# A change to a kernel

A Trainium2 kernel in raw Bass. Each change is traced through the code before it is run; then its result is given, and at the end why.

## The inputs

From the reference program:

~~~python
D_MODEL = 1024
BATCH = 1
SEQ = 512
DEPTH = 2
DEC_BATCH = 1
DEC_SEQ = 32
PAST_LEN = 128
CHUNK = 64
N_EVEN = (DEPTH + 1) // 2
N_ODD = DEPTH // 2
ALPHA = (2 * DEPTH) ** 0.25
BETA = (8 * DEPTH) ** -0.25
LN_EPS = 1e-5
D_MIX = D_MODEL
GLA_HEADS = 4
GLA_DV = D_MIX // 2 // GLA_HEADS
GLA_DK = GLA_DV // 2
GLA_GATE_RANK = 16
GLA_GATE_TAU = 16.0
POOL_GROUPS = 4
POOL_WIDTH = D_MIX // 2
POOL_CH = POOL_WIDTH // POOL_GROUPS
POOL_WINDOWS = (2, 4, 8, 16)
POOL_HIST = 15
D_IN_EVEN = 2 * GLA_HEADS * GLA_DK + 2 * GLA_HEADS * GLA_DV + GLA_GATE_RANK + POOL_WIDTH
MLA_HEADS = 8
MLA_NOPE = 64
MLA_ROPE = 32
MLA_V = 64
MLA_Q_RANK = 256
MLA_KV_RANK = 128
ROPE_THETA = 10000.0
ATTN_Q_BLOCK = 128
MLA_SCALE = (MLA_NOPE + MLA_ROPE) ** -0.5
GMLP_GROUPS = 4
GMLP_WIDTH = D_MIX - MLA_HEADS * MLA_V
GMLP_CH = GMLP_WIDTH // GMLP_GROUPS
GMLP_CHUNK = 128
D_IN_ODD = MLA_Q_RANK + MLA_KV_RANK + MLA_ROPE + 2 * GMLP_WIDTH
N_GROUPS = 4
EXPERTS_PER_GROUP = 8
TOP_K = 2
~~~

The reference program's inputs, by name, type and shape:

~~~text
x_prompt: float32 [1, 512, 1024]
x_sample: float32 [1, 32, 1024]
state_gla: float32 [1, 1, 4, 64, 128]
state_pool: float32 [1, 1, 15, 512]
cache_mla_ckv: float32 [1, 1, 128, 128]
cache_mla_kpe: float32 [1, 1, 128, 32]
w_in_even: float32 [1, 1024, 2064]
w_gate_up: float32 [1, 16, 256]
b_gate: float32 [1, 256]
gla_norm_g: float32 [1, 128]
pool_w: float32 [1, 4, 128, 128]
pool_scale: float32 [1, 512]
w_out_even: float32 [1, 1024, 1024]
w_in_odd: float32 [1, 1024, 1440]
mla_q_norm_g: float32 [1, 256]
mla_w_uq: float32 [1, 256, 768]
mla_kv_norm_g: float32 [1, 128]
mla_w_uk: float32 [1, 128, 512]
mla_w_uv: float32 [1, 128, 512]
gmlp_norm_g: float32 [1, 512]
gmlp_norm_b: float32 [1, 512]
gmlp_ws: float32 [1, 4, 128, 128]
gmlp_bs: float32 [1, 4, 128]
w_out_odd: float32 [1, 1024, 1024]
ln_mix_g: float32 [2, 1024]
ln_mix_b: float32 [2, 1024]
router_group_w: float32 [2, 1024, 4]
router_group_b: float32 [2, 4]
router_expert_w: float32 [2, 1024, 32]
router_expert_b: float32 [2, 32]
expert_w1: float32 [2, 32, 1024, 256]
expert_w3: float32 [2, 32, 1024, 256]
expert_w2: float32 [2, 32, 256, 1024]
ln_ffn_g: float32 [2, 1024]
ln_ffn_b: float32 [2, 1024]
~~~

## The kernel

This version passes the check below. Parts that the changes do not touch are left out, as marked.

~~~python
import concourse.bass as bass
from concourse import mybir
from contextlib import ExitStack
import numpy as np
F32 = mybir.dt.float32
I32 = mybir.dt.int32
U32 = mybir.dt.uint32
ALU = mybir.AluOpType
ACT = mybir.ActivationFunctionType
AX = mybir.AxisListType
P = 128
DM = 1024
KT = DM // P
SEQ, DEC, PAST = 512, 32, 128
TOK = SEQ + DEC
ROWS = [128, 128, 128, 128, 32]
NT = len(ROWS)
# ... lines 18 to 35 left out
GH, GK, GV, GR = 4, 64, 128, 16
# ... lines 37 to 40 left out
def constant_table():
# ... lines 42 to 58 left out
    for w in (2, 4, 8, 16):
# ... lines 60 to 63 left out
        before = (i[:, None] - P) > (i[None, :] - w)
        put(c, f"before{w}", before / w)
        put(c, f"history{w}", ((np.arange(15)[:, None] - 15) > (np.arange(DEC)[None, :] - w)) / w)
    put(c, "causal", ((i[:, None] <= i[None, :]) & (chunk[:, None] == chunk[None, :])) * 1.0)
    inv = (10000.0 ** (-np.arange(16, dtype=np.float32) * 2.0 / 32)).astype(np.float32)
    pos = np.concatenate([np.arange(SEQ), PAST + np.arange(DEC)])
# ... lines 70 to 94 left out
class Stage(ExitStack):
# ... lines 96 to 98 left out
    def sb(self, name, shape, dt=F32):
        return self.enter_context(self.nc.sbuf_tensor(self.prefix + name, shape, dt))
    def sem(self, name):
        self.sems.append(self.nc.alloc_semaphore(self.prefix + "s_" + name))
        return self.sems[-1]
# ... lines 104 to 111 left out
        self.sem, self.n = sem, 0
# ... lines 113 to 116 left out
class Norm:
    def __init__(self, nc, sb, sem, name, ring=2, by_act=False):
# ... lines 119 to 156 left out
    def scalar(self, act, t, n, src=None):
        A, i = self.nc.scalar, t % self.ring
        act.wait_ge(self.var, t + 1)
        A.activation(self.rstd[0:n, i:i + 1], self.ve[0:n, i:i + 1], ACT.Sqrt).then_inc(self.root, 1)
        if self.by_act and t < NT - 1:
            act.wait_ge(self.root, t + 1)
            A.activation(self.shift[0:n, i:i + 1], self.neg[0:n, i:i + 1], ACT.Copy, scale=self.rstd[0:n, i:i + 1]).then_inc(self.shifted, 1)
# ... lines 164 to 183 left out
        self.S, self.layer, self.more = S, layer, None
# ... lines 185 to 209 left out
class Logits:
    FIRST = 2 * (Weights.W13 + Weights.W2)
    def __init__(self, nc, S, W, order, banks):
        self.nc, self.S, self.W, self.order, self.banks = nc, S, W, order, banks
# ... lines 214 to 232 left out
    def turn(self, pe, i):
        t = self.order[i]
        n = ROWS[t]
        for h in range(2):
# ... lines 237 to 239 left out
            for q in range(4):
                k = 4 * h + q
                mm = self.nc.tensor.transpose(self.S.bank[self.banks[m % 4]][:, q * P:q * P + n], self.S.x_tok[0:n, t, k * P:(k + 1) * P], self.S.ident("ident")[0:n, 0:n])
            mm.then_inc(self.turned, 1)
    def copy(self, act, i):
        n = ROWS[self.order[i]]
        for h in range(2):
# ... lines 247 to 250 left out
            self.nc.scalar.activation(self.ring[:, i % 2, 4 * h:4 * h + 4, 0:n], self.S.bank[self.banks[m % 4]][:].rearrange("p (k n) -> p k n", k=4)[:, :, 0:n],
                                      ACT.Copy).then_inc(self.copied, 1)
# ... lines 253 to 262 left out
def out_products(T, lower, upper, t, catT, wo, rows):
    n = ROWS[t]
    if t < 4:
        for h, bank in enumerate((lower, upper)):
            for k in rows:
                mm = T.matmul(bank[0:n, :], catT[:, k, 0:n], wo[:, k, h * HALF:(h + 1) * HALF], start=(k == 4), stop=(k == 3))
    else:
        for k in rows:
            for q in range(4):
                mm = T.matmul(lower[DEC * q:DEC * (q + 1), 0:256], catT[:, k, 0:n], wo[:, k, q * 256:(q + 1) * 256], start=(k == 4), stop=(k == 3))
    return mm
def residual(V, lower, upper, t, x_tok, s):
    n = ROWS[t]
    parts = [(lower[0:n, :], HALF), (upper[0:n, :], HALF)] if t < 4 else [(lower[DEC * q:DEC * (q + 1), 0:256], 256) for q in range(4)]
    for i, (y, width) in enumerate(parts):
        cols = slice(i * width, (i + 1) * width)
        ins = V.scalar_tensor_tensor(s[0:n, cols], x_tok[0:n, t, cols], ALPHA, y, ALU.mult, ALU.add)
# ... lines 280 to 309 left out
def out_half(T, lower, upper, t, catT, wo, rows):
    n = ROWS[t]
    if t < 4:
        for h, bank in enumerate((lower, upper)):
            for k in rows:
                mm = T.matmul(bank[0:n, :], catT[:, k, 0:n], wo[:, k, h * HALF:(h + 1) * HALF], start=(k == 4), stop=(k == 3))
    else:
        for k in rows:
            for q in range(4):
                mm = T.matmul(lower[DEC * q:DEC * (q + 1), 0:256], catT[:, k, 0:n], wo[:, k, q * 256:(q + 1) * 256], start=(k == 4), stop=(k == 3))
    return mm
def even_mixer(nc, S, W):
    bank, x_tok, ident = S.bank, S.x_tok, S.ident("ident")
    QK = 2 * GH * GK
    VW = GH * GV
    COLS = [0, QK, QK + VW, QK + 2 * VW + GR]
    GCOL = QK + 2 * VW
    ORDER = [0, 4, 1, 2, 3]
    PLACE = [ORDER.index(t) for t in range(NT)]
    NCH = [1 if t == 4 else 2 for t in ORDER]
    CDONE = [sum(NCH[:j]) for j in range(NT + 1)]
    OUT_BANKS = [(2, 3), (0, 1), (2, 3), (0, 1), (2, 3)]
    R = W.logits = Logits(nc, S, W, ORDERS[0], [0, 1, 4, 5])
    with Stage(nc, "m0_") as ctx:
        sb, sem = ctx.sb, ctx.sem
        C = Constants(nc, ctx, S, "even", "m0_const")
        w = [S.shared[:, c * KT * 512:(c + 1) * KT * 512].rearrange("p (k n) -> p k n", k=KT) for c in range(4)]
        wg = sb("wg", [P, KT, 32])
        wo = sb("wo", [P, KT, DM])
        xT = sb("xT", [P, KT, TOK])
        wgu = sb("wgu", [P, GH * GK])
        place_one = sb("place_one", [1, 32])
        one_row = sb("one_row", [1, TOK // 2])
        pw = sb("pw", [P, 4, P])
        pscale = sb("pscale", [P, 4])
        gn = sb("gn", [P, 1])
        state = sb("state", [P, 2, 2, GV])
        state_s = sb("state_s", [P, 2, 2, GV])
        qk = sb("qk", [P, 3, QK])
        v = sb("v", [P, 3, VW])
        r = sb("r", [P, 3, VW])
        xp = sb("xp", [P, 4, 512])
        hist = xp[0:15, 3, :]
        la = sb("la", [P, NT, 256])
        bT = sb("bT", [P, 2, P])
        dm_ = sb("dmid", [P, 2, P])
        de = sb("dend", [P, 2, P])
        e1 = sb("e1", [P, 4, 2, P])
        q1 = sb("q1", [P, 2, 2, P])
        k1, k2 = e1[:, 1, :, :], e1[:, 2, :, :]
        gT = e1[:].rearrange("p a m n -> p (a m n)")[:, 0:TOK]
        q2 = sb("q2", [P, 2, P])
        k2t = sb("k2t", [P, 256])
        sT = sb("sT", [P, GH, P])
        ssq = sb("ssq", [P, GH])
        rs, rh, rq = sb("rs", [P, GH]), sb("rh", [P, GH]), sb("rq", [P, GH])
        co = sb("co", [P, VW])
        er = co
        mixT = sb("mixT", [P, 4, P])
        sq = mixT
# ... lines 370 to 376 stand in the diff
        p_in, in_sb = sem("p_in"), sem("in_sb")
        p_z, a_gate, d_la, p_b, d_d, a_exp, d_q, p_s, d_s = (sem(x) for x in ("p_z", "a_gate", "d_la", "p_b", "d_d", "a_exp", "d_q", "p_s", "d_s"))
        p_k2, a_k2, p_mix, a_mix, p_pool, a_pool = (sem(x) for x in ("p_k2", "a_k2", "p_mix", "a_mix", "p_pool", "a_pool"))
        p_sps, p_oc, d_st, a_sq, a_er, d_o, p_c, a_c = (sem(x) for x in ("p_sps", "p_oc", "d_st", "a_sq", "a_er", "d_o", "p_c", "a_c"))
        p_y, d_y, d_zero, d_gn, d_one = sem("p_y"), sem("d_y"), sem("d_zero"), sem("d_gn"), sem("d_one")
        dch, ach = Chain(sem("d_chain")), Chain(sem("a_chain"))
        block = ctx.enter_context(nc.Block(no_gpsimd_drain=True))
        D = S.d
# ... lines 385 to 396 stand in the diff
            sp.wait_ge(p_in, 4 * NT)
            R.load(sp)
            W.load_first(sp, range(2))
            for j, dst in ((1, S.o["gla_state_sample"]), (4, S.o["gla_state_prompt"])):
                sp.wait_ge(d_st, CDONE[j + 1])
                src = state_s if j == 1 else state
                for h in range(2):
                    sp.dma_start(dst[0, 0].rearrange("(m h) k v -> h k m v", h=2)[h], src[64 * h:64 * h + 64, :, h, :]).then_inc(S.out_done, 16)
            for j, t in enumerate(ORDER):
                sp.wait_ge(ln.done, j + 1)
                n = ROWS[t]
                sp.dma_start(S.x_rows.rearrange("(t h) c -> t (h c)", h=2)[t * P:t * P + n, :], x_tok[0:n, t, :]).then_inc(S.x_stored, 16)
            sp.wait_ge(S.out_done, 64)
        @block.scalar
        def _(act):
# ... lines 412 to 421 stand in the diff
            act.dma_start(gn[:], D["gla_norm_g"][0:1, :].rearrange("o p -> p o")).then_inc(small, 16)
            act.dma_start(hist, D["state_pool"][0, 0]).then_inc(small, 16)
# ... lines 424 to 434 stand in the diff
            ins.then_inc(a_g, 1)
            act.wait_ge(p_z, 1)
            for q in range(2):
                ins = A.activation(la[:, 2 * q:2 * q + 2, :].rearrange("p t n -> p (t n)"), bank[6 + q][:], ACT.Abs)
            alink(ins)
            ins = A.activation(la[0:DEC, 4, :], bank[5][0:DEC, 0:256], ACT.Abs)
            alink(ins)
            A.activation(la[:, 0:4, :], la[:, 0:4, :], ACT.Exp, scale=-1.0)
            alink(A.activation(la[0:DEC, 4, :], la[0:DEC, 4, :], ACT.Exp, scale=-1.0))
            A.activation(la[:, 0:4, :], la[:, 0:4, :], ACT.Ln, bias=1.0)
            A.activation(la[0:DEC, 4, :], la[0:DEC, 4, :], ACT.Ln, bias=1.0).then_inc(a_gate, 1)
            act.dma_start(ln.g[:], D["ln_mix_g"][0:1, :].to_broadcast([P, DM])).then_inc(ln_in, 16)
            act.dma_start(ln.b[:], D["ln_mix_b"][0:1, :].to_broadcast([P, DM])).then_inc(ln_in, 16)
            def evacuate(j, c):
                n = ROWS[ORDER[j]]
                act.wait_ge(p_in, 4 * j + c + 1)
                if j >= 3:
                    if c == 0:
                        act.wait_ge(p_b, j - 2)
                    elif c == 1:
                        act.wait_ge(p_sps, j - 2)
                    elif c == 2:
                        act.wait_ge(d_o, j - 2)
                dst = (qk[0:n, j % 3, :], v[0:n, j % 3, :], r[0:n, j % 3, :], xp[0:n, j % 4, :])[c]
                src = bank[c % 2][0:n, :] if j != 1 else bank[0][DEC * c:DEC * (c + 1), :]
                A.activation(dst, src, ACT.Copy).then_inc(in_sb, 1)
            for j in range(2):
                for c in range(4):
                    evacuate(j, c)
            act.wait_ge(d_gn, 1)
            for j, t in enumerate(ORDER):
                n = ROWS[t]
                ahead = j + 2 if j + 2 < NT else None
                act.wait_ge(d_d, j + 1)
                if j >= 1:
                    act.wait_ge(d_st, CDONE[j])
                    act.wait_ge(p_k2, j)
                A.activation(e1[:, 0, :, 0:n], dm_[:, :, 0:n], ACT.Exp)
                A.activation(e1[:, 1, :, 0:n], dm_[:, :, 0:n], ACT.Exp, scale=-1.0)
                A.activation(e1[:, 2, :, 0:n], de[:, :, 0:n], ACT.Exp)
                A.activation(e1[:, 3, :, 0:n], bT[:, :, 0:n], ACT.Exp).then_inc(a_exp, 1)
                if ahead:
                    evacuate(ahead, 0)
                act.wait_ge(in_sb, 4 * j + 3)
                if j >= 1:
                    act.wait_ge(p_c, j)
                A.activation(er[0:n, :], r[0:n, j % 3, :], ACT.Tanh, scale=0.5).then_inc(a_er, 1)
                act.wait_ge(p_k2, j + 1)
                A.activation(k2t[0:n, :], bank[4][0:n, 0:256], ACT.Copy).then_inc(a_k2, 1)
                if ahead:
                    evacuate(ahead, 1)
                act.wait_ge(p_mix, j + 1)
                if j >= 1:
                    act.wait_ge(a_sq, j)
                A.activation(mixT[:, :, 0:n], bank[6][:].rearrange("p (g n) -> p g n", g=4)[:, :, 0:n], ACT.Copy).then_inc(a_mix, 1)
                if ahead:
                    evacuate(ahead, 2)
                act.wait_ge(p_pool, j + 1)
                for g in range(4):
                    ins = A.activation(cat(j)[:, 4 + g, :], bank[6][:, g * P:g * P + n], ACT.Copy, scale=pscale[:, g:g + 1])
                ins.then_inc(a_pool, 1)
# ... lines 496 to 502 left out
                A.activation(cat(j)[:, 0:4, :], bank[6][:].rearrange("p (g n) -> p g n", g=4)[:, :, 0:n], ACT.Copy, scale=gn[:, 0:1]).then_inc(a_c, 1)
# ... lines 504 to 506 left out
        def _(dve):
# ... lines 508 to 510 left out
            V.memset(wg[:], 0.0).then_inc(d_zero, 1)
            V.memset(wgu[:], 0.0).then_inc(d_zero, 1)
            link(V.memset(place_one[:], 0.0))
            V.memset(place_one[0:1, GR:GR + 1], 1.0)
            V.memset(one_row[:], 1.0).then_inc(d_one, 1)
            V.memset(state[:], 0.0).then_inc(d_zero, 1)
            V.memset(state_s[:], 0.0).then_inc(d_zero, 1)
# ... lines 518 to 523 left out
            V.scalar_tensor_tensor(la[0:DEC, 4, :], bank[5][0:DEC, 0:256], 0.0, la[0:DEC, 4, :], ALU.min, ALU.subtract).then_inc(d_la, 1)
            dve.wait_ge(small, 112)
            V.tensor_scalar(gn[:], gn[:], 0.5, None, ALU.mult).then_inc(d_gn, 1)
            def output(j):
# ... lines 528 to 531 left out
                link(residual(V, lower, upper, t, x_tok, x_tok[:, t, :]))
                dve.sem_inc(d_y, 1)
                ln.statistics(dve, j, n, x_tok[:, t, :])
                if j == 0:
                    dve.wait_ge(ln_in, 32)
                ln.finish(dve, j, n, x_tok[:, t, :], x_tok[:, t, :])
            for j, t in enumerate(ORDER):
                n = ROWS[t]
                nch, w_ = NCH[j], min(64, n)
                st = state if t < 4 else state_s
                dve.wait_ge(p_b, j + 1)
                if j >= 1:
                    dve.wait_ge(a_exp, j)
                link(V.tensor_copy(bT[:, :, 0:n], bank[4][:, 256:512].rearrange("p (m n) -> p m n", m=2)[:, :, 0:n]))
                for m in range(2):
                    b4 = bT[:, m, 0:n].rearrange("p (c i) -> p c i", i=w_)
                    V.tensor_tensor(dm_[:, m, 0:n].rearrange("p (c i) -> p c i", i=w_), b4, b4[:, :, w_ // 2 - 1:w_ // 2].to_broadcast([P, nch, w_]), ALU.subtract)
                    ins = V.tensor_tensor(de[:, m, 0:n].rearrange("p (c i) -> p c i", i=w_), b4[:, :, w_ - 1:w_].to_broadcast([P, nch, w_]), b4, ALU.subtract)
                link(ins)
                V.tensor_scalar(dm_[:, :, 0:n], dm_[:, :, 0:n], 80.0, -80.0, ALU.min, ALU.max).then_inc(d_d, 1)
                dve.wait_ge(a_exp, j + 1)
                z5 = bank[5][:].rearrange("p (m n) -> p m n", m=4)
                if j >= 1:
                    dve.wait_ge(p_oc, CDONE[j])
                for h in range(2):
                    hs = slice(64 * h, 64 * h + 64)
                    V.scalar_tensor_tensor(q1[hs, :, h, 0:n], z5[hs, 0:2, 0:n], GK ** -0.5, e1[hs, 0, :, 0:n], ALU.mult, ALU.mult)
                V.tensor_tensor(k1[:, :, 0:n], z5[:, 2:4, 0:n], e1[:, 1, :, 0:n], ALU.mult)
                V.tensor_tensor(k2[:, :, 0:n], z5[:, 2:4, 0:n], e1[:, 2, :, 0:n], ALU.mult)
                link(V.scalar_tensor_tensor(q2[:, :, 0:n], z5[:, 0:2, 0:n], GK ** -0.5, e1[:, 3, :, 0:n], ALU.mult, ALU.mult))
                dve.sem_inc(d_q, 1)
                dve.wait_ge(p_s, j + 1)
                for h in range(GH):
                    ins = V.copy_predicated(sT[0:n, h, 0:n], C("causal")[0:n, 0:n].bitcast(U32), bank[6][0:n, h * P:h * P + n])
                ins.then_inc(d_s, 1)
                dve.wait_ge(a_er, j + 1)
                link(V.scalar_tensor_tensor(r[0:n, j % 3, :], er[0:n, :], 1.0, r[0:n, j % 3, :], ALU.add, ALU.mult))
                if j >= 3:
                    output(2 * j - 6)
                for c in range(nch):
                    dve.wait_ge(p_sps, j + 1)
                    dve.wait_ge(p_oc, CDONE[j] + c + 1)
                    for m in range(2):
                        for h in range(2):
                            hs = slice(64 * h, 64 * h + 64)
                            ins = V.scalar_tensor_tensor(st[hs, m, h, :], st[hs, m, h, :], e1[hs, 3, m, c * 64 + w_ - 1:c * 64 + w_],
                                                         bank[5 - c][hs, (2 * m + h) * P:(2 * m + h + 1) * P], ALU.mult, ALU.add)
                    link(ins)
                    dve.sem_inc(d_st, 1)
                dve.wait_ge(a_sq, j + 1)
                inverse_root(V, link, rs[0:n, :], rh[0:n, :], rq[0:n, :], ssq[0:n, :])
                for h in range(GH):
                    hs = slice(h * GV, (h + 1) * GV)
                    ins = V.scalar_tensor_tensor(co[0:n, hs], bank[7][0:n, hs], rs[0:n, h:h + 1], r[0:n, j % 3, hs], ALU.mult, ALU.mult)
                ins.then_inc(d_o, 1)
                if j >= 3:
                    output(2 * j - 5)
            output(4)
        @block.gpsimd
        def _(pool):
            for j, dst in ((1, S.o["pool_state_sample"]), (4, S.o["pool_state_prompt"])):
                n = ROWS[ORDER[j]]
                pool.wait_ge(in_sb, 4 * j + 4)
                pool.dma_start(dst[0, 0], xp[n - 15:n, j % 4, :]).then_inc(S.out_pool, 16)
            pool.wait_ge(S.out_pool, 32)
        @block.tensor
        def _(pe):
# ... lines 599 to 606 stand in the diff
                        pe.wait_ge(a_xT, i - 3)
                    for q in range(4):
                        k = 4 * h + q
                        mm = T.transpose(bank[i % 4][:, q * P:q * P + n], x_tok[0:n, t, k * P:(k + 1) * P], ident[0:n, 0:n])
                    mm.then_inc(p_xT, 1)
            pe.wait_ge(a_xT, 2 * NT)
            pe.wait_ge(g_in, 16)
            pe.wait_ge(d_one, 1)
            for h in range(2):
                for k in range(KT):
                    q = k % 4
                    mm = T.matmul(bank[4 + h][32 * q:32 * q + 32, 0:272], wg[:, k, :], xT[:, k, h * 272:(h + 1) * 272], start=(k < 4), stop=(k >= 4 and q > 0))
                mm = T.matmul(bank[4 + h][0:32, 0:272], place_one[:], one_row[:], start=False, stop=True)
            mm.then_inc(p_g, 1)
            def project(j, c):
                t = ORDER[j]
                n = ROWS[t]
                if j == 0:
                    pe.wait_ge(w_in[c], 16)
                    if c >= 2:
                        pe.wait_ge(in_sb, c - 1)
                if j == 1:
                    pe.wait_ge(in_sb, 3)
                    for k in range(KT):
                        for g in range(4):
                            mm = T.matmul(bank[0][DEC * g:DEC * (g + 1), :], xT[:, k, t * P:t * P + n], w[g][:, k, :], start=(k == 0), stop=(k == KT - 1))
                    mm.then_inc(p_in, 4)
                    return
                if j >= 2:
                    pe.wait_ge(in_sb, max(8, 4 * j + c - 1))
                for k in range(KT):
                    mm = T.matmul(bank[c % 2][0:n, :], xT[:, k, t * P:t * P + n], w[c][:, k, :], start=(k == 0), stop=(k == KT - 1))
                mm.then_inc(p_in, 1)
            def out_pool(j):
                lower, upper = (bank[i] for i in OUT_BANKS[j])
                pe.wait_ge(a_pool, j + 1)
                pe.wait_ge(wo_in, 16)
                if j == 1:
                    pe.wait_ge(in_sb, 4 * NT)
                if j >= 2:
                    pe.wait_ge(d_y, j - 1)
                out_half(T, lower, upper, ORDER[j], cat(j), wo, range(4, 8))
            def out_heads(j):
                lower, upper = (bank[i] for i in OUT_BANKS[j])
                pe.wait_ge(a_c, j + 1)
                out_half(T, lower, upper, ORDER[j], cat(j), wo, range(0, 4)).then_inc(p_y, 1)
            def between(j, i):
                if j + 2 < NT:
                    project(j + 2, i)
                elif j == 3:
                    if i == 0:
                        out_pool(0)
                    elif i == 1:
                        out_heads(0)
                    elif i == 2:
                        out_pool(1)
                        out_heads(1)
                    else:
                        out_pool(2)
                else:
# ... lines 667 to 675 left out
            pe.wait_ge(up_in, 80)
# ... lines 677 to 684 left out
            pe.wait_ge(small, 112)
            for j, t in enumerate(ORDER):
# ... lines 687 to 721 left out
                def carried(c):
                    if j == 0 and c == 0:
                        pe.wait_ge(d_zero, 3)
# ... lines 725 to 732 left out
                for g, win in enumerate((2, 4, 8, 16)):
                    now = C(f"first{win}" if t == 0 else f"window{win}")[0:n, 0:n]
                    parts = [(xp[0:n, j % 4, g * P:(g + 1) * P], now)]
                    if 0 < t < 4:
                        parts.append((xp[:, PLACE[t - 1] % 4, g * P:(g + 1) * P], C(f"before{win}")))
                    elif t == 4:
                        parts.append((hist[:, g * P:(g + 1) * P], C(f"history{win}")[0:15, :]))
# ... lines 740 to 765 left out
def odd_mixer(nc, S, W):
    bank, x_tok, ident, D = S.bank, S.x_tok, S.ident("ident"), S.d
    KEYS = SEQ + PAST + DEC
    FIRST, FW = [0, AW, AW + MW], [AW, MW, MW]
    KPOS = [0, 128, 256, 384, SEQ + PAST]
    with Stage(nc, "m1_") as ctx:
# ... lines 772 to 776 left out
        with Stage(nc, "m1w_") as wc, ExitStack() as inner:
            w = [S.shared[:, KT * FIRST[c]:KT * (FIRST[c] + FW[c])].rearrange("p (k n) -> p k n", k=KT) for c in range(3)]
            at = KT * (FIRST[2] + FW[2])
            xT = S.shared[:, at:at + KT * TOK].rearrange("p (k n) -> p k n", k=KT)
# ... lines 781 to 819 left out
            small, g_zero = sem("small"), sem("g_zero")
# ... lines 821 to 825 left out
            p_k, a_k, p_val, d_val, d_zero = sem("p_k"), sem("a_k"), sem("p_val"), sem("d_val"), sem("d_zero")
# ... lines 827 to 830 left out
            def _(sp):
                win = D["w_in_odd"][0].rearrange("(k p) n -> p k n", p=P)
# ... lines 833 to 837 left out
                def load_w(c):
                    sp.dma_start(w[c], win[:, :, FIRST[c]:FIRST[c] + FW[c]]).then_inc(w_in[c], 16)
# ... lines 840 to 844 left out
                sp.dma_start(fg[:], D["ln_ffn_g"][0:1, :].to_broadcast([P, DM])).then_inc(ln_w, 16)
                sp.dma_start(fb[:], D["ln_ffn_b"][0:1, :].to_broadcast([P, DM])).then_inc(ln_w, 16)
# ... lines 847 to 856 left out
                sp.dma_start(S.o["gmlp_v_sample"][0, 0], gv[0:DEC, (NT - 1) % 2, :]).then_inc(S.out_done, 16)
                sp.wait_ge(S.out_done, S.OUT_ODD)
            @block.scalar
            def _(act):
# ... lines 861 to 863 left out
                act.dma_start(fgT[:], D["ln_ffn_g"][0].rearrange("(k p) -> p k", p=P), allow_slow_non_contiguous=True).then_inc(lnT_w, 16)
                act.dma_start(fbT[:], D["ln_ffn_b"][0].rearrange("(k p) -> p k", p=P), allow_slow_non_contiguous=True).then_inc(lnT_w, 16)
                def turned_z(t):
# ... lines 867 to 870 left out
                    for k in range(KT):
                        ins = A.activation(xT[:, k, t * P:t * P + n], bank[4 + k // 4][:, (k % 4) * P:(k % 4) * P + n], ACT.Identity,
                                           bias=fbT[:, k:k + 1], scale=fgT[:, k:k + 1])
                    ins.then_inc(a_z, 1)
                def evacuate(t, c):
                    n, i = ROWS[t], 3 * t + c
                    act.wait_ge(p_in, i + 1)
                    src = bank[i % 2][0:n, 0:FW[c]] if t < 4 else bank[0][DEC * c:DEC * (c + 1), 0:FW[c]]
                    if c == 0:
# ... lines 880 to 882 left out
                        A.activation(lat[0:n, t % 2, :], src, ACT.Copy).then_inc(in_sb, 1)
# ... lines 884 to 889 left out
                def prompt_keys(pair):
                    act.wait_ge(p_key, pair + 1)
                    for h in range(2):
                        ins = A.activation(kT[0:MN, 2 * pair + h, 0:SEQ], bank[(pair + 1) % 2][MN * h:MN * (h + 1), 0:SEQ], ACT.Copy)
# ... lines 894 to 910 left out
                act.dma_start(ws[:], D["gmlp_ws"][0].rearrange("g t s -> t g s")).then_inc(ws_in, 16)
                act.dma_start(C.tile[:], C.source).then_inc(ws_in, 16)
                act.dma_start(ckvn[:, NT, :], D["cache_mla_ckv"][0, 0]).then_inc(cache_in, 16)
                act.wait_ge(d_zero, 1)
                act.dma_start(kst[:, NT, MN:QW], D["cache_mla_kpe"][0, 0]).then_inc(cache_in, 16)
                for dst, src in ((qg, D["mla_q_norm_g"][0:1, :].to_broadcast([P, QR])), (kg, D["mla_kv_norm_g"][0:1, :].to_broadcast([P, P])),
                                 (vg, D["gmlp_norm_g"][0:1, :].to_broadcast([P, MW])), (vb, D["gmlp_norm_b"][0:1, :].to_broadcast([P, MW])),
                                 (wuq, D["mla_w_uq"][0].rearrange("(k p) n -> p k n", p=P)), (wuk, D["mla_w_uk"][0]), (wuv, D["mla_w_uv"][0]),
                                 (bs, D["gmlp_bs"])):
                    act.dma_start(dst[:], src).then_inc(small, 16)
# ... lines 921 to 925 left out
                for t, n in enumerate(ROWS):
# ... lines 927 to 935 left out
                    A.activation(cqT[:, :, 0:n], bank[3][:, 0:256].rearrange("p (k n) -> p k n", k=2)[:, :, 0:n], ACT.Copy)
                    A.activation(ckvT[:, KPOS[t]:KPOS[t] + n], bank[3][:, 256:256 + n], ACT.Copy).then_inc(a_cqT, 1)
# ... lines 938 to 944 left out
                    for h in range(2):
                        ins = A.activation(qr[0:n, 4 * h:4 * h + 4, :].rearrange("p h d -> p (h d)"), bank[4 + h][0:n, 0:4 * QW], ACT.Copy)
# ... lines 947 to 955 left out
                    for h in range(2):
                        ins = A.activation(qT[0:QW, 4 * h:4 * h + 4, t * P:t * P + n], bank[6 + h][0:QW, :].rearrange("p (h n) -> p h n", h=4)[:, :, 0:n], ACT.Copy)
                    ins.then_inc(a_qT, 1)
                prompt_keys(3)
                for pair in range(4):
                    act.wait_ge(p_k, pair + 1)
                    for h in range(2):
                        ins = A.activation(kT[0:MN, 2 * pair + h, SEQ:KEYS], bank[pair][MN * h:MN * (h + 1), 0:KEYS - SEQ], ACT.Copy)
                    ins.then_inc(a_k, 1)
            @block.vector
            def _(dve):
# ... lines 967 to 970 left out
                dve.sem_inc(d_zero, 1)
                def summed(t):
                    n = ROWS[t]
                    src = x_tok[0:n, t, :]
# ... lines 975 to 992 left out
                dve.wait_ge(small, 128)
# ... lines 994 to 1045 left out
                for i, (slot, rows) in enumerate([(t, P) for t in range(4)] + [(4, PAST), (5, DEC)]):
# ... lines 1047 to 1049 left out
            def _(pool):
# ... lines 1051 to 1054 left out
                pool.wait_ge(small, 128)
                pool.wait_ge(ln_w, 32)
                def tokens(t):
                    n = ROWS[t]
                    pool.wait_ge(p_z, t + 1)
                    G.tensor_tensor(x_tok[0:n, t, :], x_tok[0:n, t, :], fg[0:n, :], ALU.mult).then_inc(g_gain, 1)
                    pool.wait_ge(g_gain, t + 1)
                    G.tensor_tensor(x_tok[0:n, t, :], x_tok[0:n, t, :], fb[0:n, :], ALU.add).then_inc(g_tok, 1)
# ... lines 1063 to 1071 left out
            def _(pe):
                T = nc.tensor
                def project(t, c):
# ... lines 1075 to 1081 left out
                    if t == 4:
                        for k in range(KT):
                            for g in range(3):
                                mm = T.matmul(bank[0][DEC * g:DEC * (g + 1), 0:FW[g]], xT[:, k, t * P:t * P + n], w[g][:, k, :], start=(k == 0), stop=(k == KT - 1))
                        mm.then_inc(p_in, 3)
                        return
                    for k in range(KT):
                        mm = T.matmul(bank[i % 2][0:n, 0:FW[c]], xT[:, k, t * P:t * P + n], w[c][:, k, :], start=(k == 0), stop=(k == KT - 1))
# ... lines 1090 to 1104 left out
                def turn_z(t):
# ... lines 1106 to 1111 left out
                    for k in range(KT):
                        mm = T.transpose(bank[4 + k // 4][:, (k % 4) * P:(k % 4) * P + n], x_tok[0:n, t, k * P:(k + 1) * P], ident[0:n, 0:n])
# ... lines 1114 to 1126 left out
                pe.wait_ge(small, 128)
# ... lines 1128 to 1182 left out
                for i, (at, rows) in enumerate([(0, P), (128, P), (256, P), (384, P), (SEQ, PAST), (SEQ + PAST, DEC)]):
# ... lines 1184 to 1186 left out
        with Stage(nc, "m1a_") as ac:
# ... lines 1188 to 1195 left out
            catS = ab("catS", [P, KT, DEC])
# ... lines 1197 to 1199 left out
            wo_in, ln_in = sem("wo_in"), sem("ln_in")
# ... lines 1201 to 1205 left out
            KB = [[(k, k * P, P) for k in range(t + 1)] for t in range(4)] + [[(4, SEQ, PAST), (5, SEQ + PAST, DEC)]]
# ... lines 1207 to 1210 left out
            def _(sp):
                sp.dma_start(wo[:], D["w_out_odd"][0].rearrange("(k p) n -> p k n", p=P)).then_inc(wo_in, 16)
                sp.dma_start(ln.g[:], D["ln_mix_g"][1:2, :].to_broadcast([P, DM])).then_inc(ln_in, 16)
                sp.dma_start(ln.b[:], D["ln_mix_b"][1:2, :].to_broadcast([P, DM])).then_inc(ln_in, 16)
                R.load(sp)
                W.load_first(sp, range(2))
                for t, n in enumerate(ROWS):
                    sp.wait_ge(ln.done, t + 1)
                    sp.dma_start(S.x_rows.rearrange("(t h) c -> t (h c)", h=2)[t * P:t * P + n, :], x_tok[0:n, t, :]).then_inc(S.x_stored, 16)
            @block.tensor
            def _(pe):
# ... lines 1222 to 1263 left out
                def sample_products(rows):
                    for k in rows:
                        for q in range(4):
                            mm = T.matmul(bank[2][DEC * q:DEC * (q + 1), 0:256], catS[:, k, :], wo[:, k, q * 256:(q + 1) * 256], start=(k == 4), stop=(k == 3))
# ... lines 1268 to 1313 left out
            def _(act):
                A = nc.scalar
                def turned_u(t, source):
# ... lines 1317 to 1321 left out
                    A.activation(cat[:, 4:8, 0:n], bank[source][:].rearrange("p (k n) -> p k n", k=4)[:, :, 0:n], ACT.Copy).then_inc(a_u, 1)
                def turned_att(t, source):
# ... lines 1324 to 1326 left out
                    A.activation(cat[:, 0:4, 0:n], bank[source][:].rearrange("p (k n) -> p k n", k=4)[:, :, 0:n], ACT.Copy).then_inc(a_att, 1)
# ... lines 1328 to 1343 left out
            def _(dve):
# ... lines 1345 to 1357 left out
                def turned(i):
# ... lines 1359 to 1365 left out
                    else:
                        V.tensor_copy(pT[:, i % 4, 0, 0:n], bank[3 + i % 2][:, 0:n])
                        V.tensor_copy(pT[0:DEC, i % 4, 1, 0:n], bank[3 + i % 2][0:DEC, P:P + n]).then_inc(d_pT, 1)
# ... lines 1369 to 1377 left out
                def output(t):
                    lower, upper = (bank[6], bank[7]) if t < 4 else (bank[2], None)
                    dve.wait_ge(p_y, t + 1)
                    link(residual(V, lower, upper, t, x_tok, x_tok[:, t, :]))
                    dve.sem_inc(d_y, 1)
                def normed(t):
                    ln.finish(dve, t, ROWS[t], x_tok[:, t, :], x_tok[:, t, :])
                maximum(0)
                maximum(1)
                for i in range(N_ITEMS):
# ... lines 1388 to 1395 left out
                    if h == 1 and t >= 2:
                        ln.statistics(dve, t - 2, ROWS[t - 2], x_tok[:, t - 2, :])
                    if h == 2 and t >= 2:
                        if t == 2:
                            dve.wait_ge(ln_in, 32)
                        normed(t - 2)
                normalise(NT - 1)
                ln.statistics(dve, NT - 2, P, x_tok[:, NT - 2, :])
                normed(NT - 2)
                output(NT - 1)
                ln.statistics(dve, NT - 1, DEC, x_tok[:, NT - 1, :])
# ... lines 1407 to 1410 left out
def moe(nc, S, W):
    bank, x_tok, ident, gates = S.bank, S.x_tok, S.ident("ident"), S.gates
# ... lines 1413 to 1416 left out
    with Stage(nc, L) as ctx:
# ... lines 1418 to 1426 left out
        with Stage(nc, L) as rc:
# ... lines 1428 to 1516 left out
            def _(act):
# ... lines 1518 to 1523 left out
                for t, n in enumerate(ROWS):
                    nc.scalar.activation(x_tok[0:n, t, :], x_tok[0:n, t, :], ACT.Copy, scale=ALPHA).then_inc(a_res, 1)
                act.wait_ge(a_res, NT)
            @block.vector
            def _(dve):
# ... lines 1529 to 1534 left out
                def choose(first, last):
                    s, c = slice(first, last), last - first
                    dve.wait_ge(R.ready, last)
                    if first <= SAMPLE < last:
                        ins = V.tensor_tensor(lg[0:DEC, SAMPLE, :], R.place(SAMPLE, DEC), bias[0:DEC, :], ALU.add)
# ... lines 1540 to 1638 left out
        with Stage(nc, L) as ec:
# ... lines 1640 to 1778 left out
            def _(act):
                end = act.value_load(meta[0:1, MAXB:MAXB + 1], min_val=NE, max_val=MAXB)
                def x_copy(m, j):
                    act.wait_ge(xT_ps, m + 3)
                    nc.scalar.activation(xTs[:, j, :, :].rearrange("p k n -> p (k n)"), bank[j][:], ACT.Copy).then_inc(xT_sb, 1)
                def upper(m, j):
                    act.wait_ge(h_ps, m + 1)
                    nc.scalar.activation(up[:, j, :], bank[2 + j][SLOTS:P, :], ACT.Copy).then_inc(h_up, 1)
# ... lines 1787 to 1853 left out
def combine(nc, S, layer, turned=None):
    bank, x_tok, ident, gates = S.bank, S.x_tok, S.ident("ident"), S.gates
    with Stage(nc, f"c{layer}_") as cc:
# ... lines 1857 to 1861 left out
        ln_w, summed, first, p_xT, a_xT = cs("ln_w"), cs("summed"), cs("first"), cs("p_xT"), cs("a_xT")
# ... lines 1863 to 1875 left out
        def _(act):
            A = nc.scalar
            def turn(t):
                n = ROWS[t]
                for h in range(2):
                    act.wait_ge(p_xT, 2 * t + h + 1)
                    A.activation(turned[0][:, 4 * h:4 * h + 4, t * P:t * P + n],
                                 bank[(2 * t + h) % 4][:].rearrange("p (k n) -> p k n", k=4)[:, :, 0:n], ACT.Copy).then_inc(a_xT, 1)
            for t, n in enumerate(ROWS):
                A.activation(s[0:n, t, :], x_tok[0:n, t, :], ACT.Copy, scale=ALPHA).then_inc(first, 1)
            for t, n in enumerate(ROWS):
                ln.scalar(act, t, n, s[:, t, :])
                if turned and t >= 1:
                    turn(t - 1)
            if turned:
                turn(NT - 1)
        @block.vector
        def _(dve):
            V = nc.vector
            for t, n in enumerate(ROWS):
                src = s[0:n, t, :]
                dve.wait_ge(y_in[t % 3], 16 * (t // 3 + 1))
                dve.wait_ge(first, t + 1)
                for k in range(2):
                    ln.link(dve, V.scalar_tensor_tensor(src, yin[0:n, t % 3, k, :], gates[0:n, ORDERS[layer].index(t), k:k + 1], src, ALU.mult, ALU.add))
                dve.sem_inc(summed, 1)
                if t == 0:
                    dve.wait_ge(ln_w, 32)
                ln.vector(dve, t, n, s[:, t, :], x_tok[:, t, :])
        @block.gpsimd
        def _(pool):
            pool.wait_ge(ln_w, 32)
            for t, n in enumerate(ROWS):
                ln.pool(pool, t, n, s[:, t, :], x_tok[:, t, :])
            pool.wait_ge(ln.done, NT)
        @block.tensor
        def _(pe):
            if turned:
                for t, n in enumerate(ROWS):
                    pe.wait_ge(ln.done, t + 1)
                    for h in range(2):
                        i = 2 * t + h
                        if i >= 4:
                            pe.wait_ge(a_xT, i - 3)
                        for q in range(4):
                            k = 4 * h + q
                            mm = nc.tensor.transpose(bank[i % 4][:, q * P:q * P + n], x_tok[0:n, t, k * P:(k + 1) * P], ident[0:n, 0:n])
                        mm.then_inc(p_xT, 1)
def combine_last(nc, S, layer):
    bank, x_tok, ident, gates = S.bank, S.x_tok, S.ident("ident"), S.gates
    with Stage(nc, f"c{layer}_") as cc:
        cb, cs = cc.sb, cc.sem
        yin = cb("y", [P, NT, 2, DM])
        out = cb("out", [P, 2, DM])
        weight = cb("weight", [P, 2 * NT, P])
        g, b = cb("ffn_g", [P, DM]), cb("ffn_b", [P, DM])
        st, mv, ve, rstd = cb("st", [P, 2, 12]), cb("mv", [P, 2, 2]), cb("ve", [P, 2]), cb("rstd", [P, 2])
        y_in = [cs(f"y_in{t}") for t in range(NT)]
        ln_w, d_weight, p_sum, d_var, a_root, d_out = cs("ln_w"), cs("d_weight"), cs("p_sum"), cs("d_var"), cs("a_root"), cs("d_out")
        stored = [cs(f"stored{j}") for j in range(2)]
        dch = Chain(cs("d_chain"))
        block = cc.enter_context(nc.Block(no_gpsimd_drain=True))
        @block.sync
# ... lines 1939 to 1945 stand in the diff
                sp.wait_ge(d_out, t + 1)
                dst = S.o["y_prompt"][0, t * P:t * P + n, :] if t < 4 else S.o["y_sample"][0, :, :]
                sp.dma_start(dst, out[0:n, t % 2, :]).then_inc(stored[t % 2], 16)
            sp.wait_ge(stored[0], 48)
            sp.wait_ge(stored[1], 32)
        @block.tensor
        def _(pe):
            T = nc.tensor
            def product(t, w, src, start, stop):
                n = ROWS[t]
                for h in range(2):
                    mm = T.matmul(bank[2 * (t % 4) + h][0:n, :], w[0:n, 0:n], src[0:n, h * HALF:(h + 1) * HALF], start=start, stop=stop)
                return mm
            def residual_part(t):
# ... lines 1960 to 1973 stand in the diff
            for t, n in enumerate(ROWS):
                act.wait_ge(d_var, t + 1)
                if t >= 2:
                    act.wait_ge(d_out, t - 1)
                A.activation(rstd[0:n, t % 2:t % 2 + 1], ve[0:n, t % 2:t % 2 + 1], ACT.Sqrt).then_inc(a_root, 1)
        @block.vector
        def _(dve):
            V = nc.vector
            def link(ins):
                dve.wait_ge(dch.sem, dch.inc(ins))
            for t in range(NT):
                for k in range(2):
                    ins = V.tensor_scalar(weight[:, 2 * t + k, :], ident, gates[:, t, k:k + 1], None, ALU.mult)
                ins.then_inc(d_weight, 1)
            def statistics(t):
                n, j = ROWS[t], t % 2
                dve.wait_ge(p_sum, t + 1)
                for h in range(2):
                    ins = V.bn_stats(st[0:n, j, 6 * h:6 * h + 6], bank[2 * (t % 4) + h][0:n, :])
                link(ins)
                link(V.bn_aggr(mv[0:n, j, :], st[0:n, j, :]))
                if t >= 2:
                    dve.wait_ge(a_root, t - 1)
                link(V.tensor_scalar(ve[0:n, j:j + 1], mv[0:n, j, 1:2], EPS, None, ALU.add))
                V.reciprocal(ve[0:n, j:j + 1], ve[0:n, j:j + 1]).then_inc(d_var, 1)
            def finish(t):
                n, j = ROWS[t], t % 2
                if t == 0:
                    dve.wait_ge(ln_w, 32)
                if t >= 2:
                    dve.wait_ge(stored[j], 16 * (t // 2))
                for h in range(2):
                    hs = slice(h * HALF, (h + 1) * HALF)
                    ins = V.scalar_tensor_tensor(out[0:n, j, hs], bank[2 * (t % 4) + h][0:n, :], mv[0:n, j, 0:1], g[0:n, hs], ALU.subtract, ALU.mult)
                link(ins)
                dve.wait_ge(a_root, t + 1)
                V.scalar_tensor_tensor(out[0:n, j, :], out[0:n, j, :], rstd[0:n, j:j + 1], b[0:n, :], ALU.mult, ALU.add).then_inc(d_out, 1)
            for t in range(NT):
                statistics(t)
                finish(t)
        @block.gpsimd
        def _(pool):
            pool.wait_ge(d_out, NT)
def stream_step(nc, d, o, places):
    with ExitStack() as ctx:
        S = State()
        S.d, S.o, S.places = d, o, places
        S.x_tok = ctx.enter_context(nc.sbuf_tensor("x_tok", [P, NT, DM], F32))
        S.ident = Constants(nc, ctx, S, "all", "ident")
        S.bank = [ctx.enter_context(nc.psum_tensor(f"bank{i}", [P, 512], F32)) for i in range(8)]
        S.shared = ctx.enter_context(nc.sbuf_tensor("shared", [P, max(4 * KT * 512, 2 * (Weights.W13 + Weights.W2) + KT * TOK)], F32))
        S.gates = ctx.enter_context(nc.sbuf_tensor("gates", [P, NT, 2], F32))
        S.out_done = ctx.enter_context(nc.semaphore("out_done"))
        S.x_stored = ctx.enter_context(nc.semaphore("x_stored"))
        S.out_pool = ctx.enter_context(nc.semaphore("out_pool"))
        S.x_rows = nc.dram_tensor("x_rows", [2 * TOK, HALF], F32, kind="Internal").ap()
        S.y_rows = nc.dram_tensor("y_rows", [4 * TOK, HALF], F32, kind="Internal").ap()
        S.y_pairs = S.y_rows.rearrange("(t k h) c -> t k (h c)", k=2, h=2)
        S.OUT_ODD = 16 * (4 + 2 * NT + 1)
        with Weights(nc, S, 0) as W:
            even_mixer(nc, S, W)
# ... lines 2035 to 2046 left out
_OUTS = [("y_prompt", (1, SEQ, DM)), ("y_sample", (1, DEC, DM)),
         ("gla_state_prompt", (1, 1, GH, GK, GV)), ("gla_state_sample", (1, 1, GH, GK, GV)),
         ("pool_state_prompt", (1, 1, 15, 512)), ("pool_state_sample", (1, 1, 15, 512)),
         ("mla_ckv_prompt", (1, 1, SEQ, P)), ("mla_ckv_sample", (1, 1, DEC, P)),
         ("mla_kpe_prompt", (1, 1, SEQ, MR)), ("mla_kpe_sample", (1, 1, DEC, MR)),
         ("gmlp_v_sample", (1, 1, DEC, MW))]
# ... lines 2053 to 2072 left out
~~~

## The check

Each version is built for the chip and then run in the instruction-level simulator with its race detector on. The run must end, and the outputs must be finite and agree with the reference within bounds. A version can fail by a data race, a semaphore race, a deadlock, NaN or inf, wrong values, a read of memory that it has not written, or a refusal by the build. The simulator fills memory that was never written with NaN and refuses most reads of bytes that still belong to an earlier tile.

## Change 1, to the kernel above

~~~diff
--- before.py
+++ after.py
@@ -370,7 +370,7 @@
         ln = RowNorm(nc, sb, sem, "mix", 2)
         def cat(j):
             return xT[:, :, ORDER[j] * P:ORDER[j] * P + ROWS[ORDER[j]]]
-        x_in, c_in, g_in, up_in, small, ln_in = [sem(f"x_in{i}") for i in range(3)], sem("c_in"), sem("g_in"), sem("up_in"), sem("small"), sem("ln_in")
+        x_in, c_in, g_in, up_in, small, ln_in = [sem(f"x_in{i}") for i in range(NT)], sem("c_in"), sem("g_in"), sem("up_in"), sem("small"), sem("ln_in")
         w_in = [sem(f"w_in{c}") for c in range(4)]
         wo_in = sem("wo_in")
         p_xT, a_xT, p_g, a_g = sem("p_xT"), sem("a_xT"), sem("p_g"), sem("a_g")
@@ -385,12 +385,10 @@
         @block.sync
         def _(sp):
             sp.dma_start(S.ident.tile[:], S.ident.source).then_inc(c_in, 16)
-            sp.dma_start(x_tok[:, 0:2, :], D["x_prompt"][0, 0:256, :].rearrange("(t p) d -> p t d", p=P)).then_inc(x_in[0], 16)
-            sp.dma_start(x_tok[:, 2:4, :], D["x_prompt"][0, 256:512, :].rearrange("(t p) d -> p t d", p=P)).then_inc(x_in[1], 16)
-            sp.dma_start(x_tok[0:DEC, 4, :], D["x_sample"][0]).then_inc(x_in[2], 16)
+            for t in range(4):
+                sp.dma_start(x_tok[:, t, :], D["x_prompt"][0, t * P:(t + 1) * P, :]).then_inc(x_in[t], 16)
+            sp.dma_start(x_tok[0:DEC, 4, :], D["x_sample"][0]).then_inc(x_in[4], 16)
             win = D["w_in_even"][0].rearrange("(k p) n -> p k n", p=P)
-            sp.wait_ge(d_zero, 1)
-            sp.dma_start(wg[:, :, 0:GR], win[:, :, GCOL:GCOL + GR]).then_inc(g_in, 16)
             for c in range(4):
                 sp.dma_start(w[c], win[:, :, COLS[c]:COLS[c] + 512]).then_inc(w_in[c], 16)
             sp.dma_start(wo[:], D["w_out_even"][0].rearrange("(k p) n -> p k n", p=P)).then_inc(wo_in, 16)
@@ -412,10 +410,17 @@
             A = nc.scalar
             def alink(ins):
                 act.wait_ge(ach.sem, ach.inc(ins))
+            act.wait_ge(d_zero, 1)
+            act.dma_start(wg[:, :, 0:GR], D["w_in_even"][0].rearrange("(k p) n -> p k n", p=P)[:, :, GCOL:GCOL + GR]).then_inc(g_in, 16)
             act.wait_ge(d_zero, 2)
             for q in range(4):
                 act.dma_start(wgu[32 * q:32 * q + GR, :], D["w_gate_up"][0]).then_inc(up_in, 16)
             act.dma_start(wgu[GR:GR + 1, :], D["b_gate"][0:1, :]).then_inc(up_in, 16)
+            for i in range(2 * NT):
+                t, h = i // 2, i % 2
+                n = ROWS[t]
+                act.wait_ge(p_xT, i + 1)
+                A.activation(xT[:, 4 * h:4 * h + 4, t * P:t * P + n], bank[i % 4][:].rearrange("p (k n) -> p k n", k=4)[:, :, 0:n], ACT.Copy).then_inc(a_xT, 1)
             act.dma_start(C.tile[:], C.source).then_inc(small, 16)
             act.dma_start(pw[:], D["pool_w"][0].rearrange("g c d -> c g d")).then_inc(small, 16)
             act.dma_start(pscale[:], D["pool_scale"]).then_inc(small, 16)
@@ -424,11 +429,6 @@
             act.wait_ge(d_zero, 4)
             for h in range(2):
                 act.dma_start(state_s[64 * h:64 * h + 64, :, h, :], D["state_gla"][0, 0].rearrange("(m h) k v -> h k m v", h=2)[h]).then_inc(small, 16)
-            for i in range(2 * NT):
-                t, h = i // 2, i % 2
-                n = ROWS[t]
-                act.wait_ge(p_xT, i + 1)
-                A.activation(xT[:, 4 * h:4 * h + 4, t * P:t * P + n], bank[i % 4][:].rearrange("p (k n) -> p k n", k=4)[:, :, 0:n], ACT.Copy).then_inc(a_xT, 1)
             act.wait_ge(p_g, 1)
             for h in range(2):
                 ins = A.activation(gT[:, h * 272:(h + 1) * 272], bank[4 + h][:, 0:272], ACT.Copy)
@@ -599,8 +599,7 @@
             T = nc.tensor
             pe.wait_ge(c_in, 16)
             for t, n in enumerate(ROWS):
-                if t % 2 == 0:
-                    pe.wait_ge(x_in[t // 2], 16)
+                pe.wait_ge(x_in[t], 16)
                 for h in range(2):
                     i = 2 * t + h
                     if i >= 4:
@@ -1939,7 +1938,7 @@
         def _(sp):
             for t, n in enumerate(ROWS):
                 sp.dma_start(yin[0:n, t, :, :], S.y_pairs[t * P:t * P + n, :, :]).then_inc(y_in[t], 16)
-                if t == 0:
+                if t == 1:
                     sp.dma_start(g[:], S.d["ln_ffn_g"][layer:layer + 1, :].to_broadcast([P, DM])).then_inc(ln_w, 16)
                     sp.dma_start(b[:], S.d["ln_ffn_b"][layer:layer + 1, :].to_broadcast([P, DM])).then_inc(ln_w, 16)
             for t, n in enumerate(ROWS):
@@ -1960,14 +1959,15 @@
                 if t >= 4:
                     pe.wait_ge(d_out, t - 3)
                 product(t, ident, x_tok[:, t, :], True, False)
-            residual_part(0)
+            for t in range(4):
+                residual_part(t)
             for t in range(NT):
                 pe.wait_ge(d_weight, t + 1)
                 pe.wait_ge(y_in[t], 16)
                 product(t, weight[:, 2 * t, :], yin[:, t, 0, :], False, False)
                 product(t, weight[:, 2 * t + 1, :], yin[:, t, 1, :], False, True).then_inc(p_sum, 1)
-                if t + 1 < NT:
-                    residual_part(t + 1)
+                if t == 2:
+                    residual_part(4)
         @block.scalar
         def _(act):
             A = nc.scalar
~~~

### Trace

1. The diff, hunk by hunk.
 - `x_in` grows from 3 semaphores to `NT` = 5.
 - The sync queue loads `x_tok` in five DMAs, one per tile. Its `wait_ge(d_zero, 1)` and the `wg` DMA are removed.
 - The ACT stream gains `act.wait_ge(d_zero, 1)` and the `wg` DMA on `g_in`. The `xT` evacuation loop (banks 0 to 3, `p_xT`, `a_xT`) moves ahead of the `small` DMAs.
 - The loop's old place, before `act.wait_ge(p_g, 1)`, is emptied.
 - PE waits on `x_in[t]` for every tile.
 - In `combine_last`, the `g` and `b` DMAs on `ln_w` go after the second `yin` load.
 - Also in `combine_last`, `residual_part(0..3)` runs up front over all eight banks, and `residual_part(4)` runs after the products of t = 2.

2. Input tiles. For t = 0 to 3, `x_tok[:, t, :]` is [128, 1024] and `D["x_prompt"][0, t * P:(t + 1) * P, :]` is [128, 1024]. The last DMA fills [32, 1024] and increments `x_in[4]`. Each semaphore receives one 16, and `pe.wait_ge(x_in[t], 16)` meets exactly that. The Trainium skill's DMA page says that only the full 16 shows that all data landed, and that two DMAs in flight should not share a semaphore; neither point is broken. The two old waits for pairs and the one for the sample become five waits, so no tile lacks one. DVE first touches `x_tok` in `residual`, behind PE products that come long after the transposes. The stores through `sp` sit behind `ln.done`.

3. The semaphore list has five entries from the comprehension, and the other five names unpack as before: `x_in, c_in, g_in, up_in, small, ln_in`. The names `x_in3` and `x_in4` are new under the prefix `m0_s_`. The printed semaphores of this stage come to about fifty, against the 256 on the core, of which some are reserved, so two more are a small growth.

4. Did removing the sync wait leave anything open? It stood before `wg`, `w[c]` and `wo`. `d_zero` at 1 stands for `V.memset(wg[:], 0.0)` only. The `w[c]` views lie in `S.shared` and `wo` is its own tensor, neither of which is memset in the printed DVE lines. The wait protected `wg` alone, and the same wait now precedes the DMA on ACT. The destination `wg[:, :, 0:GR]` and the source slice of 16 contiguous floats are unchanged, and ACT may issue a plain DMA. The two names match: `win` was `D["w_in_even"][0].rearrange(...)`, which ACT now spells out. PE still has `pe.wait_ge(g_in, 16)` before the first `wg` matmul.

5. `d_zero` is incremented only by DVE, in the order `wg`, `wgu`, `state`, `state_s`. ACT waits for 1, 2 and later 4. Since DVE is a strict FIFO, value 1 means `wg` and value 2 means `wgu`. Each increment hangs on the memset itself, so it fires at completion.

6. Can the moved evacuation loop deadlock? ACT at i = 0 waits for `p_xT` ≥ 1. PE needs `c_in` and `x_in[0]`, both issued by sync without any wait now. At i = 4 PE needs `a_xT` ≥ 1, which ACT gave at i = 0. At i = 9 PE needs `a_xT` ≥ 6, given at i = 5. ACT ends at `p_xT` = 10, with `a_xT` = 10, which meets `pe.wait_ge(a_xT, 2 * NT)`. Nothing in that chain needs `small`. PE's `g_in` wait is met by a DMA issued before the loop, and `d_one` comes from DVE. The printed DVE memsets have no wait on ACT; the three lines before them are left out.

7. Who needs the delayed `small` DMAs? They are C, `pw`, `pscale`, `gn`, `hist` and two for `state_s`: seven, 112 in all. PE waits `small` ≥ 112 before the tile loop, and DVE waits 112 before `gn`. ACT issues all seven before `act.wait_ge(p_g, 1)`, so it cannot be waiting on a consumer of them. ACT's own read of `gn` is behind `d_gn`; its read of `pscale` is behind `p_pool`, which follows PE's wait.

8. `hist` is `xp[0:15, 3, :]`. Does the later DMA now meet an evacuation into that slot? `evacuate(0, 3)` and `evacuate(1, 3)` write slots 0 and 1. Slot 3 is written for j = 3, inside the main loop, after PE's `small` wait has fed `p_pool`. The loop that moved writes `xT`, not `xp`. No overlap appears.

9. The same for `gT`, which aliases `e1`: it is written after `p_g`, and the moved loop neither reads nor writes `e1`. `bank[4 + h]` for the gate is separate from banks 0 to 3. `project(0, 0)` follows the `a_xT` wait of 10, so bank 0 has been drained.

10. `combine_last`, the sync side: the `yin` loads carry no wait, so `g` and `b` are still issued unconditionally, and `ln_w` reaches 32. `finish(0)` waits for that. The stores begin only afterwards, so there is no cycle.

11. The early residuals: t = 0 writes banks 0 and 1, t = 1 banks 2 and 3, t = 2 banks 4 and 5, t = 3 banks 6 and 7, all with `start=True`. The skill's PSUM page says that such a write clears bits over its own bank and the quadrants it writes. Four groups are open together, but each bank holds one, so no start erases another's bits. The later products use `start=False` in the same banks and rows and accumulate onto the residual. The order of summation per tile is also unchanged.

12. The fifth residual reuses banks 0 and 1, rows 0 to 31. It comes after `p_sum` = 3 and waits `d_out` ≥ 1. `d_out` = 1 comes after `bn_stats` and the `ALU.subtract` read of both banks in `finish(0)`, through `link(ins)`. Does this wait close a circle now that it precedes the products of t = 3? `finish(0)` needs `p_sum` 1, `a_root` 1 and `ln_w` 32, none of which needs t = 3. ACT needs `d_var` 1 for its first root. PE then passes, runs t = 3 into banks 6 and 7, and t = 4 into banks 0 and 1. `p_sum` ends at 5, as `statistics(4)` requires.

13. Could the early writes to banks 2 to 7, or reads of `x_tok`, meet work left from `moe`? Formerly `residual_part(1)` stood behind `d_weight` ≥ 1 and `y_in[0]`; now it has only the block boundary before it. `residual_part(0)` already relied on that boundary for banks 0 and 1, which the printed `x_copy` on ACT reads, and for `x_tok`, whose scaling is followed by `act.wait_ge(a_res, NT)`. All the new tensors of this stage also take space released by earlier stages. The end of `moe` and the code of `Stage` are left out, so this closes on the block structure and not on a visible barrier.

14. Weighing: no printed line gives a race, a circular wait, an uncovered read or a changed value. The riskiest new access is PE's start write to banks 2 to 7 at the head of `combine_last`; the later reuse, of banks 0 and 1 only, is closed by `pe.wait_ge(d_out, t - 3)`, and the beginning of the early writes by the end of the preceding block. The forecast is that the version passes, with a small remainder for that boundary.

Verdict before the run: it passes the check (chance of passing: 91 in 100).

### Result

The version passed the check.

## Why change 1 passed

A near version failed with a data race:

~~~text
RaceCondition: Single-core race (core 0)
READ(x_tok) without proper synchronization with prior op WRITE(x_tok) that updates m0_s_x_in1 to 16, but this READ only waited on m0_s_x_in1 >= 0. The prior op is SDMA packets on HWDGE queue of SP (qSPDynamicHW) engines 0,1,2,3,4,5,6,7,8,9,10,11,12,13,14,15 (#2 on engine 0).
Prior Instruction I-54 :  SP DMACopy out=[dt.float32@x_tok_set+1024:[[5120, 128], [1, 1024]]] in=[dt.float32@in_x_prompt_set+131072:[[1024, 128], [1, 1024]]] queue=qSPDynamicHW mode=Copy oob_is_err=True cce_op=AluOpType.bypass single_packet=False ant_dge_precooked=True  update:S[m0_s_x_in1]+=16
[cut]
~~~

From that version to this one:

~~~diff
--- before.py
+++ after.py
@@ -600,6 +600,5 @@
             pe.wait_ge(c_in, 16)
             for t, n in enumerate(ROWS):
-                if t % 2 == 0:
-                    pe.wait_ge(x_in[t], 16)
+                pe.wait_ge(x_in[t], 16)
                 for h in range(2):
                     i = 2 * t + h
@@ -1940,5 +1939,5 @@
             for t, n in enumerate(ROWS):
                 sp.dma_start(yin[0:n, t, :, :], S.y_pairs[t * P:t * P + n, :, :]).then_inc(y_in[t], 16)
-                if t == 0:
+                if t == 1:
                     sp.dma_start(g[:], S.d["ln_ffn_g"][layer:layer + 1, :].to_broadcast([P, DM])).then_inc(ln_w, 16)
                     sp.dma_start(b[:], S.d["ln_ffn_b"][layer:layer + 1, :].to_broadcast([P, DM])).then_inc(ln_w, 16)
@@ -1961,5 +1960,6 @@
                     pe.wait_ge(d_out, t - 3)
                 product(t, ident, x_tok[:, t, :], True, False)
-            residual_part(0)
+            for t in range(4):
+                residual_part(t)
             for t in range(NT):
                 pe.wait_ge(d_weight, t + 1)
@@ -1967,6 +1967,6 @@
                 product(t, weight[:, 2 * t, :], yin[:, t, 0, :], False, False)
                 product(t, weight[:, 2 * t + 1, :], yin[:, t, 1, :], False, True).then_inc(p_sum, 1)
-                if t + 1 < NT:
-                    residual_part(t + 1)
+                if t == 2:
+                    residual_part(4)
         @block.scalar
         def _(act):
~~~

The version holds because each `x_tok` tile has its own load, its own semaphore and its own wait. The sync queue issues `x_tok[:, t, :]` with `.then_inc(x_in[t], 16)`, and PE runs `pe.wait_ge(x_in[t], 16)` for every t before the transposes.

The near version had the same five loads, as its message shows for tile 1, but kept `if t % 2 == 0:` around the wait. That waits for tiles 0, 2 and 4 only. In the kernel before change 1 the guard was sound: one DMA carried two tiles, and `pe.wait_ge(x_in[t // 2], 16)` on the even tile covered both.

The message names the write to `x_tok_set+1024`, source offset 131072 = 128 × 1024, which is tile 1. Its reader had waited only on `m0_s_x_in1 >= 0`. The reader's instruction is cut off; it is likely PE's transpose of tile 1. Tile 3 was equally unguarded by the code.

The rule comes from the message and from the Trainium skill's DMA page: the full 16 of that DMA's own semaphore shows its data landed; waiting on `x_in[0]`, the semaphore of an earlier load, proves nothing about tile 1, and the wait on `x_in[2]` comes only after PE's transposes of tile 1.

In `combine_last` the early residuals use eight separate banks, and tile 4 reuses banks 0 and 1 behind `pe.wait_ge(d_out, t - 3)`.

On a chip. No chip run of this version is shown, and a pass in the simulator leaves that open.

The trace in hindsight. The forecast was right, and step 2 decided it: five loads, five semaphores, five waits, so "no tile lacks one".

Step 11 miscounts. "Four groups are open together" should be four tiles with two halves each, so eight groups in eight banks; its conclusion of one group per bank stands. The other recounted numbers hold: seven `small` DMAs give 112, `a_xT` is needed at 1 for i = 4 and at 6 for i = 9, and the printed semaphores of the stage number 51.

Step 13 rested on left-out lines for the end of `moe` and for `Stage`; the pass settles that doubt for the simulator only. Step 9's claim that `project(0, 0)` follows the `a_xT` wait holds from the printed lines: `def project(j, c)` stands after `pe.wait_ge(a_xT, 2 * NT)` in the same PE function, so no call can come before the wait, although the call site is not printed.

To carry over. When one load that filled several tiles is split into a DMA and a semaphore per tile, check that every consumer trip waits on its own tile's semaphore, and that a guard such as `if t % 2 == 0:` written for the paired load is gone.
